# A change to a kernel

A Trainium2 kernel in raw Bass. Each change is traced through the code before it is run; then its result is given, and at the end why.

## The inputs

From the reference program:

~~~python
D_MODEL = 1024
BATCH = 1
SEQ = 512
DEPTH = 2
GRID_W = 64
CTX_LEN = 256
EXPAND = 2
D_INNER = EXPAND * D_MODEL
HG_HEAD_DIM = 128
HG_HEADS = D_INNER // HG_HEAD_DIM
HG_STREAMS = 5
FT_GROUPS = 8
FT_GROUP_DIM = D_INNER // FT_GROUPS
CHUNK = 64
N_MIXERS = 2
N_HGRN = (DEPTH + 1) // 2
N_FOURIER = DEPTH // 2
EPS = 1e-6
DEPTH_2 = 1
N_META = 16
D_RNN = 1024
N_RNN_HEADS = 4
RNN_HEAD_DIM = D_RNN // N_RNN_HEADS
RNN_CONV_WIDTH = 4
RG_LRU_C = 8.0
D_CONV = 1024
CONV_WIDTH = 31
D_FF = 2816
FFN_RESIDUAL_WEIGHT = 0.5
IN_SIZES = (D_RNN, D_RNN, D_CONV, D_CONV, D_MODEL, D_MODEL)
IN_TOTAL = sum(IN_SIZES)
IN_SPLITS = tuple(int(v) for v in np.cumsum(IN_SIZES)[:-1])
_drawn_inputs = setup_inputs
def setup_inputs(seed=0):
    out = dict(first_inputs(seed))
    for name, value in second_inputs(seed + 1).items():
        if name != "x":
            out[name + "_2"] = value
    return out
def setup_inputs(seed=0):
    import zlib
    import numpy as np
    out = dict(_drawn_inputs(seed))
    spreads = {}
    factors = {'ctx': 7.924,
     'c_ctx': 8.0,
     'ada_b': 4.779,
     'norm_g': 3.14,
     'hg_lb_logits': 6.511,
     'hg_norm_g': 4.358,
     'ffn1_norm_2': 6.461,
     'mix_norm_2': 6.388,
     'b_in_2': 9.824,
     'rnn_conv_b_2': 12.127,
     'rg_b_a_2': 61.123,
     'rg_b_x_2': 49.451,
     'conv_dw_b_2': 64.0,
     'conv_ln_g_2': 61.368,
     'conv_ln_b_2': 200.0,
     'conv_b_proj_2': 200.0,
     'ffn2_norm_2': 21.987,
     'final_norm_2': 21.067}
    for name, (base, spread) in spreads.items():
        noise = np.random.default_rng([zlib.crc32(name.encode()), seed]).standard_normal(out[name].shape)
        drawn = base * np.exp(spread * noise) if base else spread * noise
        out[name] = __import__('jax').numpy.asarray(drawn.astype(out[name].dtype))
    for name, factor in factors.items():
        out[name] = (out[name] * factor).astype(out[name].dtype)
    return out
~~~

## The kernel

This version passes the check below. Parts that the changes do not touch are left out, as marked.

~~~python
from contextlib import ExitStack
import numpy as np
import concourse.bass as bass
from concourse import mybir
F32 = mybir.dt.float32
F32R = mybir.dt.float32r
I32 = mybir.dt.int32
ALU = mybir.AluOpType
ACT = mybir.ActivationFunctionType
ds = bass.ds
P = 128
D = 1024
KD = D // P
E = 2048
HEADS = E // P
T = 512
TT = T // P
TC = 256
CT = TC // P
TA = TC + T
AT = TA // P
GROUPS = 8
META = 16
TM = META + T
HALF = TM // 2
DFF = 2816
FT = DFF // P
FF_GROUPS = (8, 8, 6)
IN_HALVES = ("f2c",)
LAG = 4
DW = 31
RW = 4
EARLY = 4
Z_BANK = 2
BLOCKS_TO_FT = HEADS * 6 + 2 * KD
BLOCKS_TO_OUT = BLOCKS_TO_FT + 4 * GROUPS
OUT_ORDER = [BLOCKS_TO_OUT + 2 * m + n for n in range(2) for m in range(EARLY)]
LATE = 2
EPS = 1e-6
LEVELS = 7
BLK = KD * P
# ... lines 42 to 47 stand in the diff
          ("dw", DW * KD), ("dwb", KD), ("ln_g", KD), ("ln_b", KD), ("cpb", KD), ("ffn2_g", KD),
          ("out_g", KD)]
VEC = {}
_at = 0
for _n, _s in _sizes:
    VEC[_n] = _at
    _at += _s
NVEC = _at
PER = {"head": 18 + 2 * (KD - 1), "mix": 74}
WIDE = (0, 1, 2, 3, 4, 5, 7, 8, 10, 11, 12, 13)
RG_A, RG_X = 6, 9
YA_BANK = (0, 2, 4, 5)
ORDER = ((0, 1, 2, 3, 4), (1, 0, 5, 4, 3))
class Own:
    def __init__(self, eng, sem):
        self.eng, self.sem, self.base, self.i, self.per, self.n = eng, sem, 0, 0, 0, 0
    def mark(self, instruction):
        instruction.then_inc(self.sem, 1)
        self.n += 1
    def wait(self, lag=0):
        self.eng.wait_ge(self.sem, self.i * self.per + self.base + self.n - lag)
    def link(self, instruction):
        self.mark(instruction)
        self.wait()
    def enter(self, i, per):
        self.base += self.n
        self.n, self.i, self.per = 0, i, per
    def leave(self, trips):
        assert self.n == self.per, f"{self.sem.name}: {self.n} signals an iteration, not {self.per}"
        self.base += trips * self.per
        self.n, self.i, self.per = 0, 0, 0
class Region:
    def __init__(self, nc, start):
        self.nc, self.at, self.start = nc, start, start
    def take(self, name, shape, dt=F32):
        size = int(np.prod(shape[1:])) * 4
        tensor = self.nc.alloc_sbuf_tensor_at(name, shape, dt, offset=self.at)
        self.at += (size + 31) // 32 * 32
        return tensor
    def over(self):
        return Region(self.nc, self.at)
def woven(t, at, size, n, first):
    wide = t.shape[2]
    step = n + (wide if first == 0 else -wide)
    return bass.AP(t, at + first * wide, [[2 * wide, P], [2 * n, size // (2 * n)], [step, 2], [1, n]])
def both(t, size, n, half):
    wide = t.shape[2]
    step = wide + (n if half == 0 else -n)
    return bass.AP(t, half * n, [[2 * wide, P], [step, 2], [2 * n, size // (2 * n)], [1, n]])
def paired(a, b, n):
    (wide, _), (step, m) = a.ap
    return bass.AP(a.tensor, a.offset, [[wide, P], [b.offset - a.offset, 2], [step, m], [0, n]])
def halves(ap):
    return ap.rearrange("p (a b) -> p a b", a=2)
def program(nc, wts, ada_in, gate_in, x_in, ctx_in, meta_in, vec_in, mask_in, ident_in, dft_in, chan_in, out):
    nblocks = wts.shape[0]
    with ExitStack() as top:
        def sem(name):
            return top.enter_context(nc.semaphore(name))
        g = Region(nc, (nc.sbuf_base + 63) // 64 * 64)
        w_raw = g.take("w_raw", [P, 2, BLK])
        w_hi = g.take("w_hi", [P, 2, BLK], F32R)
        w_lo = g.take("w_lo", [P, 2, BLK], F32R)
        vec = g.take("vec", [P, NVEC])
        ones_d = g.take("ones_d", [P, P])
        ones_h = g.take("ones_h", [P, P])
        ident = g.take("ident", [P, P])
        eps = g.take("eps", [P, 1])
        zero = g.take("zero", [P, 1])
        tiny = g.take("tiny", [P, 1])
        eps_sq = g.take("eps_sq", [P, 1])
        unused, warm = g.take("unused", [P, 1]), g.take("warm", [P, 1])
        ada0 = g.take("ada0", [P, 16, 2])
        ada1 = g.take("ada1", [P, 16, 2])
        gates = g.take("gates", [P, 16, 2])
        scale = g.take("scale", [P, 3, KD])
        csil = g.take("csil", [P, KD, 2])
        lbt = g.take("lbt", [P, 6, 2 * HEADS])
        rgc = g.take("rgc", [P, 8, KD])
        r = g.over()
# ... lines 128 to 142 left out
        q_st = h.take("q_st", [P, T])
# ... lines 144 to 147 left out
        Q = h.take("Q", [P, 2, T])
        K = h.take("K", [P, 2, TA])
        K_now = h.take("K_now", [P, 2, T])
        ksum = h.take("ksum", [P, T])
# ... lines 152 to 157 left out
        masks = h.take("masks", [P, LEVELS + 1, P], I32)
# ... lines 159 to 189 left out
        assert b.at <= r.at
# ... lines 191 to 212 left out
        ps = top.enter_context(nc.psum_tensor("ps", [P, 8, T], F32))
# ... lines 214 to 254 left out
        for f_ in ("f1", "f2"):
            sems = {k: sem(f"{f_}_{k}") for k in ("scaled", "gate", "up", "product", "hi", "lo")}
            ffn |= {f"{f_}{c}": (sems, n_ * 8) for n_, c in enumerate("abc")}
# ... lines 258 to 270 left out
        def tree(l):
            if l == 0:
                return f_st[:]
            at = TA - (TA >> (l - 1))
            return f_tree[:, :, at:at + (TA >> l)]
# ... lines 276 to 296 left out
        def _(sp):
            sp.dma_start(vec[:], vec_in).then_inc(vec_in_s, 16)
            for n, (dst, a, b_) in enumerate(ADA_LOADS):
# ... lines 300 to 315 left out
            for n, b_ in enumerate(OUT_ORDER):
# ... lines 317 to 325 left out
            for n in range(2 * KD):
                half, k = divmod(n, KD)
                c = slice(half * HALF_T, (half + 1) * HALF_T)
# ... lines 329 to 332 left out
        def _(pool):
# ... lines 334 to 339 left out
            with pool.Fori(0, HEADS - 1) as i:
                pool.wait_ge(gates_ready, i + 1)
                for l in range(LEVELS):
                    if l:
                        pool.wait_ge(tree_grown, i * LEVELS + l)
# ... lines 345 to 351 left out
            for l in range(LEVELS):
                if l:
                    pool.wait_ge(tree_grown, (HEADS - 1) * LEVELS + l)
# ... lines 355 to 365 left out
        def _(pe):
            st = Stream()
            def three(outs, whi, wlo, xhi, xlo, start, stop):
                for n, (w, x) in enumerate(((whi, xhi), (whi, xlo), (wlo, xhi))):
# ... lines 370 to 377 left out
            def tiles(s, outs, xs, ks, start, stop, first=0):
                for n, k in enumerate(ks):
                    c = slice((first + n) * P, (first + n + 1) * P)
# ... lines 381 to 402 left out
            def tile_cols(t):
                return slice(t * P, (t + 1) * P)
# ... lines 405 to 409 left out
            for n, (raw_, a, b_) in enumerate(ADA_LOADS):
# ... lines 411 to 413 left out
                        mean(N0, T, st_sum[:, 0])
                    last = nc.tensor.matmul(ps[0:2, n], csil[:, k], raw_[:, :, k * P:(k + 1) * P],
                                            start=k == 0, stop=k == KD - 1)
                last.then_inc(ada_part, 1)
                if n == 1:
                    mean(N0C, TC, st_sum[:, 1], bank=5)
            pe.wait_ge(ident_in_s, 16)
            pe.wait_ge(ada_copied, 4)
            for m_ in range(16):
                last = nc.tensor.transpose(ps[:, 7, 2 * m_:2 * m_ + 2], ada_row[:, m_ // 4, tile_cols(m_ % 4)],
                                           ident[0:2, 0:2])
            last.then_inc(ada_done, 1)
            pe.wait_ge(N0C["root"], 1)
            def tile(t):
                return slice(t * P, (t + 1) * P)
            def as_cut(N, xs, earlier=0):
                def of(k):
                    pe.wait_ge(N["lo"], k + 1 + earlier)
                    return xs(k)
                return of
            def pe_head(i, j):
                def free(k):
                    pe.wait_ge(acc_free, i * 6 + (k + (1 if k else 0)))
                parts = iter([(k, n) for k in range(2 * EARLY) for n in range(2)])
                def begin_output():
                    k, n = next(parts)
                    xs = as_cut({"lo": y_cut}, whole(y_hi, y_lo))
                    if n == 0:
                        s = take(k)
                        if k < EARLY:
                            pe.wait_ge(acc_free, HEADS * 6 - 1 + k)
                    at, half = k // EARLY * KD, (KD - (LATE if k >= EARLY else 0)) // 2
                    last = tiles(k % 2, [ps[:, k % EARLY]], xs, range(at + half * n, at + half * (n + 1)),
                                 k < EARLY and n == 0, False, half * n)
                    if n:
                        last.then_inc(w_used[k % 2], 1)
                def project(k, part):
                    if i is None:
                        begin_output()
                        return
                    a, c = Z_BANK if k == 4 else k % 2, 2 + k % 2
                    if part == "a":
                        s = take(k)
                        free(k)
                        xs = whole(h_hi, h_lo)
                        tiles(s, [ps[:, a]], as_cut(N0, xs) if j is None and k == 0 else xs, range(4), True, False)
                    elif part == "b":
                        xs = whole(h_hi, h_lo)
                        last = tiles(k % 2, [ps[:, a]], as_cut(N0, xs) if j is None and k == 0 else xs,
                                     range(4, 8), False, True, 4)
                        if k in (0, 4):
                            last.then_inc(w_used[k % 2], 1)
                    elif part == "c":
                        xs = whole(hc_hi, hc_lo, 0, TC)
                        tiles(k % 2, [ps[:, c, 0:TC]], as_cut(N0C, xs) if j is None and k == 1 else xs,
                              range(8), True, True
                              ).then_inc(w_used[k % 2], 1)
                    else:
                        free(k)
                        pe.wait_ge(gate_used, i + 2)
                        nc.tensor.matmul(ps[:, c, 2:4], modulated[:, 0], ones_h[:, 0:2], start=True, stop=True)
                        s = take(k)
                        nc.tensor.matmul(ps[:, c, 0:2], modulated[:, 1], ones_h[:, 0:2], start=True, stop=True
                                         ).then_inc(w_used[s], 1)
                def dve(n):
                    pe.wait_ge(dve_scan, j * DVE_SCAN + n)
                def act(n):
                    pe.wait_ge(act_scan, (j + 1) * ACT_SCAN + n)
                def turn_v_next():
                    if i is None:
                        return
                    pe.wait_ge(acc_free, i * 6 + 6)
                    for n, t in enumerate(range(CT, AT)):
                        last = nc.tensor.transpose(ps[:, 6, tile(n)], v_st[:, tile(t)], ident[:])
                    if j is None:
                        last.then_inc(pe_scan, 1)
                def turn_v_context():
                    if j is None:
                        return
                    act(1)
# ... lines 494 to 506 stand in the diff
                        return
                    if l == 0:
                        pe.wait_ge(act_scan, j * ACT_SCAN + 7)
                    else:
# ... lines 511 to 518 stand in the diff
                def turn_k(g_):
                    if j is None:
                        return
                    pe.wait_ge(k_grown, j * LEVELS + LEVELS)
                    act(2 + g_)
                    for x, (n, d) in enumerate(steps(g_)):
                        last = nc.tensor.transpose(ps[:, 6, tile(x)], K[:, d, tile(ORDER[d][n])], ident[:])
                    last.then_inc(pe_scan, 1)
                def outer(g_):
                    if j is None:
                        return
                    act(3 + g_)
                    dve((7, 8, 9)[g_])
                    for x, (n, d) in enumerate(steps(g_)):
                        last = nc.tensor.matmul(ps[:, 4 + g_ % 2, tile(x)], KT[:, x], V[:, ORDER[d][n]],
                                                start=True, stop=True)
                    last.then_inc(pe_scan, 1)
                def output():
                    if j is None:
                        return
                    dve(11)
                    for t in range(TT):
                        o = ps[:, 7, tile(t)]
                        nc.tensor.matmul(o, V[:, CT + t], ST[:, t], start=True, stop=False)
                        nc.tensor.matmul(o, states[:, 1 + t, 0], Q[:, 0, tile(t)], start=False, stop=False)
                        last = nc.tensor.matmul(o, states[:, 4 - t, 1], Q[:, 1, tile(t)], start=False, stop=True)
                    last.then_inc(pe_scan, 1)
                def norm():
                    if j is None:
                        return
                    act(6)
                    nc.tensor.matmul(ps[:, 5], ones_h[:], osq[:], start=True, stop=True).then_inc(pe_scan, 1)
                project(0, "a"); project(0, "b"); diagonal(); level(0)
                project(1, "a"); level(1); turn_v_context(); project(1, "b"); level(2)
                project(1, "c"); level(3); project(2, "a"); level(4); project(2, "b"); level(5)
                project(2, "c"); level(6); project(3, "a"); turn_k(0); project(3, "b"); outer(0)
                turn_k(1); project(3, "c"); outer(1); turn_k(2); project(4, "a"); outer(2)
                project(4, "b"); output(); project(5, "ada"); turn_v_next(); norm()
                if i is None:
                    begin_output()
                    begin_output()
            st.enter(0, 6)
            pe_head(0, None)
            st.leave(1)
            with hinted(pe, 0, HEADS - 1) as j:
                st.enter(j, 6)
                pe_head(j + 1, j)
            st.leave(HEADS - 1)
            st.enter(0, 2 * EARLY)
            pe_head(None, HEADS - 1)
            st.leave(1)
            pe.wait_ge(kept_s, EARLY)
            for n in range(LATE):
                t = HEADS - LATE + n
                pe.wait_ge(y_cut, t + 1)
                for k in range(EARLY):
                    last = three([ps[:, k]], kept_hi[:, k, n * P:(n + 1) * P], kept_lo[:, k, n * P:(n + 1) * P],
                                 [y_hi[:, t]], [y_lo[:, t]], False, n == LATE - 1)
                    if n == LATE - 1:
                        last.then_inc(early_done, 1)
            def residual(R, trips, nb, xs, n, nk=KD, done=0):
                with hinted(pe, 0, trips) as i:
                    st.enter(i, 2 * nb)
                    for a in range(2):
                        o = bank2(2 * a) if n == TM else [ps[:, 2 * a]]
                        for q in range(nb):
                            s = take(a * nb + q)
                            if q == 0:
                                pe.wait_ge(R["res"], i * 2 + (done + a + 1))
                            tiles(s, o, xs, range(q * KD, q * KD + nk), q == 0, q == nb - 1
                                  ).then_inc(w_used[s], 1)
                st.leave(trips)
            for i in range((KD - EARLY) // 2):
                st.enter(0, 4)
                for a in range(2):
                    for q in range(2):
                        s = take(a * 2 + q)
                        if q == 0:
                            pe.wait_ge(RC["res"], (3, 5, 7, 8)[i * 2 + a])
                        tiles(s, [ps[:, 2 * a]], whole(y_hi, y_lo), range(q * KD, (q + 1) * KD), q == 0, q == 1
# ... lines 599 to 610 left out
            def over_tokens(c):
                pe.wait_ge(dft_split["dve"], 1)
                pe.wait_ge(dve_ft, c * 2 + 2)
                for t in range(TT):
                    part, m_ = divmod(t, FOLD)
                    o, at = ((ps[:, 6, 0:BF], slice(0, BF)), (ps[:, 7, 0:HALF_T], slice(HALF_T, T)))[part]
                    last = three([o], t_hi[:, tile(t)], t_lo[:, tile(t)],
                                 [F_hi[:, m_, at]], [F_lo[:, m_, at]], m_ == 0, m_ == FOLD - 1)
# ... lines 619 to 709 left out
            def half_of(hi, lo, half, n):
                c = slice(TM - n + half * (n // 2), TM - n + (half + 1) * (n // 2))
# ... lines 712 to 792 left out
            def rnn_out(ks, aside=None):
                st.enter(0, len(ks))
                for n, k in enumerate(ks):
# ... lines 796 to 846 left out
        def _(act):
# ... lines 848 to 909 left out
            def act_head(i, j, f):
# ... lines 911 to 932 left out
                def stage(k):
# ... lines 934 to 938 left out
                    if k == 0:
                        if j is not None:
                            pe(2)
                        run(q_st[:], a, ACT.Silu).then_inc(acc_free, 1)
                    elif k < 3:
                        if j is not None:
                            dve(1)
                            act.wait_ge(tree_grown, j * LEVELS + 1)
# ... lines 947 to 965 left out
                def weave(l):
# ... lines 967 to 970 left out
                    else:
                        act.wait_ge(k_grown, j * LEVELS + l)
                    if l > 1:
                        pe((3, 4, 6, 7, 8)[l - 2])
                    run(K_now[:, l % 2], woven(K, TC, T, 2 ** l, 0), ACT.Copy).then_inc(k_woven, 1)
# ... lines 976 to 1134 left out
            def raw_residual(R, N, blocks, src, hi, gain, sq):
                st.enter(0, sum(blocks))
                done = 0
                for m_, nb in enumerate(blocks):
# ... lines 1139 to 1279 left out
                act.wait_ge(ln_norm, k + 1)
                run(cv[:, k], cv[:, k], ACT.Silu, bias=col("ln_b", k)).then_inc(ln_silu, 1)
                act.wait_ge(ln_silu, k + 1)
                run(n_hi[:, k, 0:T], cv[:, k], ACT.Copy).then_inc(ln_hi, 1)
            st.leave(1)
            with hinted(act, 0, KD // 2) as i:
                st.enter(i, 2)
                for a in range(2):
                    after(a)
                    act.wait_ge(mg_sum, i * 2 + (a + 1))
                    run(row(mg_hi, i * 2 + a), mt[:, a], ACT.Copy).then_inc(mg_hi_s, 1)
            st.leave(KD // 2)
            raw_residual(RM, NF2, (1,) * KD, lambda m_: row(hb, m_)[:, META:TM], lambda m_: row(n_hi, m_)[:, META:TM],
                         lambda m_: col("ffn2_g", m_), n2["sq"][:, 0, 0:T])
            fetch_root()
            root(NF2, ps[:, 6], rate2[:, 0:T])
            feed_forward(("f2a", "f2b", "f2c"), RD2, T, True, sg, hid, hid_hi, lambda: None)
            fetch_root()
            half_square(RD2, T, 0, 0)
            half_square(RD2, T, 1, 0)
            half_square(RD2, T, 0, 1)
            half_root(NOUT, T, 0)
            half_square(RD2, T, 1, 1)
            half_root(NOUT, T, 1)
        @block.vector
        def _(dve):
            st = Stream()
            own = Own(dve, own_s["dve"])
            v = nc.vector
            tt, ts, stt = v.tensor_tensor, v.tensor_scalar, v.scalar_tensor_tensor
            def cut(k, n=BLK):
                s, use = st.slot(k)
                dve.wait_ge(hi_ready[s], use + 1)
                tt(w_lo[:, s, 0:n], w_raw[:, s, 0:n], w_hi[:, s, 0:n].bitcast(F32), ALU.subtract
                   ).then_inc(lo_ready[s], 1)
            def after(k, n=BLK):
                cut(k + 2, n)
            def sum_squares(R, n, acc, sq):
                for k in range(n):
                    dve.wait_ge(R["sq"], k + 1)
                    if k:
                        dve.wait_ge(R["add"], k)
                        tt(acc, acc, sq(k), ALU.add).then_inc(R["add"], 1)
                    else:
                        v.tensor_copy(acc, sq(k)).then_inc(R["add"], 1)
            def norm_apply(N, src, gain, shift, tmp, rt_, hi, lo):
                dve.wait_ge(N["root"], 1)
                own.link(v.reciprocal(rt_, rt_))
                for k in range(KD + 1):
                    if k < KD:
                        if k > 1:
                            dve.wait_ge(N["lo"], k - 1)
                        stt(tmp(k), src(k), gain(k), rt_, ALU.mult, ALU.mult).then_inc(N["tmp"], 1)
                    if k:
                        dve.wait_ge(N["hi"], k)
                        stt(lo(k - 1), tmp(k - 1), shift(k - 1), hi(k - 1).bitcast(F32), ALU.add, ALU.subtract
                            ).then_inc(N["lo"], 1)
            def open_sums(R, acc, sq):
                v.memset(acc, 0.0).then_inc(R["add"], 1)
                v.memset(sq, 0.0).then_inc(R["sq"], 1)
            def add_square(R, m_, acc, sq):
                dve.wait_ge(R["sq"], m_ + 1)
                dve.wait_ge(R["add"], m_ + 1)
                tt(acc, acc, sq, ALU.add).then_inc(R["add"], 1)
            def close_sums(R, N, acc, sq):
                dve.wait_ge(R["sq"], KD + 1)
                dve.wait_ge(R["add"], KD + 1)
                tt(acc, acc, sq, ALU.add).then_inc(N["sum"], 1)
            for s in range(2):
                dve.sem_inc(lo_ready[s], 1)
            for R in (RC, RF, RM, RD1, RD2, *RP.values()):
                dve.sem_inc(R["res"], 2)
            dve.sem_inc(dve_ft, 1)
            dve.sem_inc(YA["res"], 2)
            for tag in ("f1a", "f2a"):
                dve.sem_inc(ffn[tag][0]["scaled"], 1)
                dve.sem_inc(ffn[tag][0]["up"], 1)
                dve.sem_inc(ffn[tag][0]["lo"], 1)
            v.memset(ones_d[:], 1.0 / D)
            v.memset(ones_h[:], 1.0 / P)
# ... lines 1360 to 1365 stand in the diff
            own.link(tt(lbt[:, 0], lb[:, 0], lb[:, 1], ALU.max))
            tt(lbt[:, 1:3], lb, lbt[:, 0:1].broadcast_to([P, 2, 2 * HEADS]), ALU.subtract).then_inc(consts_set, 1)
            lam = vec[:, VEC["lam"]:VEC["lam"] + KD]
            own.link(ts(rgc[:, 0], lam, -1.0, None, ALU.mult))
            tt(rgc[:, 0], rgc[:, 0], lam, ALU.max).then_inc(consts_set, 1)
            dve.wait_ge(small["act"], 2)
            own.link(tt(lbt[:, 3], lbt[:, 1], lbt[:, 2], ALU.add))
            own.link(v.reciprocal(lbt[:, 3], lbt[:, 3]))
            own.link(tt(lbt[:, 4], lbt[:, 1], lbt[:, 3], ALU.mult))
            own.mark(ts(lbt[:, 5], lbt[:, 4], -1.0, 1.0, ALU.mult, ALU.add))
            dve.wait_ge(small["act"], 3)
            z, w, w2, p_ = rgc[:, 1], rgc[:, 2], rgc[:, 3], rgc[:, 4]
            own.link(ts(w, z, 2.0, None, ALU.add))
            own.link(v.reciprocal(w, w))
            own.link(tt(w, w, z, ALU.mult))
            own.link(tt(w2, w, w, ALU.mult))
            own.link(ts(p_, w2, 1.0 / 19, None, ALU.mult))
            for n in range(17, 1, -2):
                own.link(stt(p_, p_, 1.0 / n, w2, ALU.add, ALU.mult))
            own.link(stt(p_, p_, 1.0, w, ALU.add, ALU.mult))
            own.link(ts(rgc[:, 5], lam, -1.0, 0.0, ALU.mult, ALU.max))
            own.link(stt(p_, p_, 2.0, rgc[:, 5], ALU.mult, ALU.add))
            ts(rgc[:, 6], p_, -8.0, None, ALU.mult)
            own.mark(ts(rgc[:, 7], p_, 8.0, None, ALU.mult))
            sum_squares(R0, KD, st_sum[:, 0], lambda k: st_tmp[:, k % 2])
            dve.wait_ge(R0["add"], KD)
            dve.sem_inc(N0["sum"], 1)
            sum_squares(R0C, KD, st_sum[:, 1, 0:TC], lambda k: st_tmpc[:, k % 2])
            dve.wait_ge(R0C["add"], KD)
            dve.sem_inc(N0C["sum"], 1)
            def over_root(N, x, rt_):
                dve.wait_ge(N["root"], 1)
                own.link(v.reciprocal(rt_, rt_))
                for k in range(KD):
                    tt(x[:, k], x[:, k], rt_, ALU.mult).then_inc(N["tmp"], 1)
            over_root(N0, x0, st_sq[:])
            cut(0)
            cut(1)
            over_root(N0C, xc, st_tmpc[:, 2])
            dve.wait_ge(ada_done, 1)
            own.link(tt(ada0[:, 0:16], ps[:, 7, 0:32].rearrange("p (m n) -> p m n", n=2),
                        vec[:, VEC["ada_b0"]:VEC["ada_b0"] + 16].unsqueeze(2).broadcast_to([P, 16, 2]), ALU.add))
            g0 = vec[:, VEC["norm_g0"]:VEC["norm_g0"] + KD]
            for n in range(2):
                own.mark(stt(scale[:, n], ada0[:, 8:16, n:n + 1].rearrange("p k n -> p (k n)"), 1.0, g0,
                             ALU.add, ALU.mult))
            own.wait()
            dve.sem_inc(ada_scaled, 1)
            def first_lo(N, x, n, tmp, hi, lo):
                for k in range(KD + 1):
                    if k < KD:
                        if k > 1:
                            dve.wait_ge(N["lo"], k - 1)
                        own.mark(ts(tmp(k), x[:, k], scale[:, n, k:k + 1], ada0[:, k, n:n + 1], ALU.mult, ALU.add))
                    if k:
                        own.wait(1 if k < KD else 0)
                        dve.wait_ge(N["hi"], k)
                        tt(lo(k - 1), tmp(k - 1), hi(k - 1).bitcast(F32), ALU.subtract).then_inc(N["lo"], 1)
            first_lo(N0, x0, 0, lambda k: st_tmp[:, k % 2], lambda k: h_hi[:, k], lambda k: h_lo[:, k])
            first_lo(N0C, xc, 1, lambda k: st_tmpc[:, k % 2], lambda k: hc_hi[:, k], lambda k: hc_lo[:, k])
            dve.wait_ge(const_in_s, 16)
            def dve_head(i, j, f):
                def pe(n):
                    dve.wait_ge(pe_scan, j * PE_SCAN + n)
                def mine(n):
                    dve.wait_ge(dve_scan, j * DVE_SCAN + n)
                def next_block(k):
                    if i is not None:
                        after(k)
                def early_after(k):
                    if i is not None:
                        return
                    if EARLY <= k + 2 < 2 * EARLY:
                        s, use = st.slot(k + 2)
                        dve.wait_ge(kept_s, k + 3 - EARLY)
                        tt(kept_lo[:, k + 2 - EARLY], w_raw[:, s, BLK - LATE * P:BLK],
                           kept_hi[:, k + 2 - EARLY].bitcast(F32), ALU.subtract)
                    cut(k + 2)
                def modulation():
                    if i is None:
# ... lines 1446 to 1450 left out
                    for n in range(KD):
                        for a, raw in enumerate((gate_raw[:], w_raw[:, s])):
# ... lines 1453 to 1462 left out
                def prepare():
# ... lines 1464 to 1474 left out
                    tt(Q[:], q_st[:].unsqueeze(1).broadcast_to([P, 2, T]), f_st[:, :, TC:TA], ALU.mult)
                    own.wait()
                    tt(ksum[:], K[:, 0, TC:TA], K[:, 1, TC:TA], ALU.add).then_inc(gates_ready, 1)
# ... lines 1478 to 1484 left out
                def merge(l):
# ... lines 1486 to 1490 left out
                    else:
                        dve.wait_ge(tree_grown, j * LEVELS + l)
# ... lines 1493 to 1496 left out
                    dve.wait_ge(k_woven, j * LEVELS + (l + 1))
                    grow(K, 0, TA, 0).then_inc(k_grown, 1)
                    if l == 0:
                        place(LEVELS, 4)
# ... lines 1501 to 1504 left out
                    last = grow(Q, TC, T, 1)
                    last.then_inc(dve_scan, 1)
                    place(l, 5 - l % 2, l == LEVELS - 1)
                def passed(g_):
                    pe((12, 14, 16)[g_])
                    if g_ == 0:
                        dve.wait_ge(tree_grown, j * LEVELS + LEVELS)
                    whole_tile = tree(LEVELS)
                    acc = ps[:, 4 + g_ % 2].rearrange("p (x c) -> p x c", c=P)
                    for x, n in enumerate(range(2 * g_, min(2 * g_ + 2, 5))):
# ... lines 1515 to 1757 left out
            def raw_residual(R, N, blocks, bank, src, factor, gain, hi, lo, add):
                st.enter(0, sum(blocks))
                done = 0
                for m_, nb in enumerate(blocks):
# ... lines 1762 to 1804 left out
            def feed_forward(tags, last_R, N, n, last, rate_, gated, product, hi, lo, meanwhile):
# ... lines 1806 to 1825 left out
                for tag, count in zip(tags, FF_GROUPS):
                    S, before = ffn[tag]
                    early = 0 if before else len(meanwhile)
                    for n_, aside in enumerate(meanwhile[0:early]):
# ... lines 1830 to 1847 left out
            def half_sum(R, N, n, a, half):
                c = slice(half * (n // 2), (half + 1) * (n // 2))
# ... lines 1850 to 1853 left out
            def half_inverse(N, n, half):
                c = slice(half * (n // 2), (half + 1) * (n // 2))
# ... lines 1856 to 2057 left out
            def finished(half, ks):
                c, x = slice(half * HALF_T, (half + 1) * HALF_T), META + half * HALF_T
# ... lines 2060 to 2082 left out
def _blocks(w, ks=None):
# ... lines 2084 to 2086 left out
    groups, at = [], 0
    for n in ks or (KD,) * (k // KD):
        part = tiles[:, :, at:at + n]
# ... lines 2090 to 2092 left out
        at += n
    return groups
def _stream(i):
# ... lines 2096 to 2110 left out
    def feed_forward(name):
        gu, down = _blocks(i[name + "_w_gu_2"][0])[0], _blocks(i[name + "_w_down_2"][0], FF_GROUPS)
        blocks, at = [], 0
        for n, d in zip(FF_GROUPS, down):
            for j in range(at, at + n):
                blocks += [gu[j], gu[FT + j]]
            blocks += list(d)
            at += n
# ... lines 2119 to 2152 left out
def _tables():
    s, t = np.arange(P)[:, None], np.arange(P)[None, :]
    masks = [(s // (2 * n) == t // (2 * n)) & (s // n != t // n) for n in (2 ** l for l in range(LEVELS))]
# ... lines 2156 to 2164 left out
    return masks, np.eye(P, dtype=np.float32), np.ascontiguousarray(seq), np.ascontiguousarray(chan)
# ... lines 2166 to 2182 left out
~~~

## The check

Each version is built for the chip and then run in the instruction-level simulator with its race detector on. The run must end, and the outputs must be finite and agree with the reference within bounds. A version can fail by a data race, a semaphore race, a deadlock, NaN or inf, wrong values, a read of memory that it has not written, or a refusal by the build. The simulator fills memory that was never written with NaN and refuses most reads of bytes that still belong to an earlier tile.

## Change 1, to the kernel above

~~~diff
--- before.py
+++ after.py
@@ -42,6 +42,7 @@
 BF = 258
 HALF_T = T // 2
 FOLD = TT // 2
+HALF_TILE = P // 2
 _sizes = [("c", 2 * KD), ("ada_b0", 16), ("gate_b", 16), ("ada_b1", 16), ("norm_g0", KD), ("norm_g1", KD),
           ("lb", 2 * 2 * HEADS), ("hg_g", 1), ("final_g", KD), ("ffn1_g", KD), ("mix_g", KD),
           ("b_in", 48), ("rw", RW * KD), ("rb", KD), ("b_a", KD), ("b_x", KD), ("lam", KD),
@@ -494,13 +495,16 @@
                     for t in range(CT):
                         last = nc.tensor.transpose(ps[:, 6, tile(t)], v_st[:, tile(t)], ident[:])
                     last.then_inc(pe_scan, 1)
+                def half_tiles(t):
+                    return [slice(t * P + x * HALF_TILE, t * P + (x + 1) * HALF_TILE) for x in range(2)]
                 def diagonal():
                     if j is None:
                         return
                     pe.wait_ge(gates_ready, j + 1)
                     for t in range(TT):
-                        last = nc.tensor.matmul(ps[:, 4, tile(t)], ksum[:, tile(t)], q_st[:, tile(t)],
-                                                start=True, stop=True)
+                        for x, c in enumerate(half_tiles(t)):
+                            last = nc.tensor.matmul(ps[x * HALF_TILE:(x + 1) * HALF_TILE, 4, c], ksum[:, c], q_st[:, c],
+                                                    start=True, stop=True)
                     last.then_inc(pe_scan, 1)
                 def level(l):
                     if j is None:
@@ -511,8 +515,12 @@
                         dve(l)
                     pe.wait_ge(k_woven, j * LEVELS + (l + 1))
                     for t in range(TT):
-                        last = nc.tensor.matmul(ps[:, 5 - l % 2, tile(t)], K_now[:, l % 2, tile(t)],
-                                                woven(Q, t * P, P, 2 ** l, 1), start=True, stop=True)
+                        cs = half_tiles(t)
+                        for x, keys in enumerate(cs):
+                            at = cs[1 - x] if l == LEVELS - 1 else keys
+                            queries = Q[:, x, at] if l == LEVELS - 1 else woven(Q, at.start, HALF_TILE, 2 ** l, 1)
+                            last = nc.tensor.matmul(ps[x * HALF_TILE:(x + 1) * HALF_TILE, 5 - l % 2, at],
+                                                    K_now[:, l % 2, keys], queries, start=True, stop=True)
                     last.then_inc(pe_scan, 1)
                 def steps(g_):
                     return [(n, d) for n in range(2 * g_, min(2 * g_ + 2, 5)) for d in range(2)]
@@ -1360,6 +1368,7 @@
             v.memset(eps[:], EPS)
             v.memset(tiny[:], 2.0 ** -100)
             v.memset(eps_sq[:], EPS * EPS)
+            v.memset(ps[:, 4:6], 0.0)
             v.memset(zero[:], 0.0).then_inc(consts_set, 1)
             dve.wait_ge(vec_in_s, 16)
             lb = vec[:, VEC["lb"]:VEC["lb"] + 4 * HEADS].rearrange("p (n c) -> p n c", n=2)
~~~

### Trace

1. The hunks in order.
- Hunk 1 adds `HALF_TILE = P // 2` = 64.
- Hunk 2 adds `half_tiles(t)` and splits each `diagonal()` matmul in two: PSUM bank 4, partitions 0:64 or 64:128, 64 columns each; reads `ksum`, `q_st`; semaphores `gates_ready`, `pe_scan`.
- Hunk 3 splits each `level(l)` matmul in two: bank `5 - l % 2`, same partition halves; reads `K_now`, `Q`; level 6 takes a plain `Q[:, x, at]` slice; semaphores `k_woven`, `pe_scan`.
- Hunk 4 adds the VectorE line `v.memset(ps[:, 4:6], 0.0)` on banks 4 and 5 ahead of the `consts_set` increment.

2. `diagonal()` by hand. t=0: x=0 writes `ps[0:64, 4, 0:64]` from `ksum[:, 0:64]` and `q_st[:, 0:64]`; x=1 writes `ps[64:128, 4, 64:128]`. t=2: columns 256:320 and 320:384. t=3: 384:448 and 448:512. These are the two diagonal 64×64 blocks of each old 128×128 result, with equal values. The consumer is `place(LEVELS, 4)`, and the eighth mask is built in left-out lines; its shape is not printed.

3. Is each operand legal? The stationary is [128, 64], the moving operand [128, 64], the output 64 partitions by 64 fp32 columns inside one bank. The Trainium skill, "TensorE: Matmul & The Clock Gate", states that the column tile position follows the output's start partition at 0/32/64/96; 0 and 64 qualify. Both operands start at SBUF partition 0 with K=128, so both halves use the same row tile and differ only in column tile, on disjoint partitions. `ksum`, `q_st`, `Q`, `K_now` are taken with the default F32.

4. Does the second `start=True` damage the first half? It clears written-bits, not data, for its own quadrants (2-3 for x=1), and every matmul has `start=True, stop=True`, so nothing accumulates.

5. Levels 0 to 5. `woven(Q, at, 64, n, 1)` has `wide` = 512, step n − 512, offset at + 512, dims `[2n, 64 // 2n], [step, 2], [1, n]`. l=0, t=0, x=0: n=1, 32 pairs; elements Q[1][0], Q[0][1], Q[1][2], …: 64 columns. l=3, t=1, x=1: at=192, n=8, 4 groups, Q[1][192:200], Q[0][200:208], … up to 256. l=5, t=3, x=1: at=448, n=32, count 1, Q[1][448:480] then Q[0][480:512]. Highest flat offset is 448+512+31 = 991 < 1024. The mask `(s // (2 * n) == t // (2 * n)) & (s // n != t // n)` needs key and query in one block of 2n ≤ 64, so every kept entry lies in a block that is written. The weave restarts at a multiple of 64, so it matches the old pattern column for column.

6. Level 6, n=64. The old `woven(Q, t*P, 128, 64, 1)` gave Q[1] for columns 0:64 and Q[0] for 64:128 of the tile. The mask keeps keys and queries in opposite halves. New x=0: keys 0:64, `at` = 64:128, `Q[:, 0, at]`, output `ps[0:64, 5, 64:128]`: Q[0], as before. x=1: keys 64:128, `at` = 0:64, `Q[:, 1, at]`: Q[1], as before. Bank `5 - 6 % 2` = 5 agrees with `place(l, 5 - l % 2, ...)`. The old code already used a count of 1 in the second dim at l=6, and at l=5 the new division is 64 // 64 = 1, not 0.

7. Semaphore counts. `last.then_inc(pe_scan, 1)` still fires once per call, on the final of 8 matmuls rather than 4. The same TensorE page states that matmuls complete in program order, so the increment covers all eight. No wait is removed.

8. Are unwritten blocks read? The body of `place` is left out; if it reads whole tiles, the skipped blocks hold earlier contents. The memset initialises both banks entirely, and afterwards, until the last head is done, they receive only matmul results: `mean(..., bank=5)` over `TC` = 256 columns, scores, `outer`, `norm`. For j=0, bank 5 columns 256:512 off-diagonal are written by the memset alone before level 6, which explains its purpose. Stale values are finite, and `masks` are I32 zeros there. PE-write to DVE-read ordering for old contents is unchanged.

9. Is the memset ordered against TensorE's first writes into banks 4 and 5? Its output is fp32, legal for a VectorE PSUM write. The first printed TensorE writers are `ps[0:2, n]` in the `ADA_LOADS` loop (`ada_copied` is awaited at 4, pointing to banks 0-3), `mean(N0, ...)` with an unprinted default bank, and `mean(N0C, ..., bank=5)`. The body of `mean` is left out, but it consumes `st_sum`, and VectorE releases it with `dve.wait_ge(R0["add"], KD)` then `dve.sem_inc(N0["sum"], 1)`, and likewise for `N0C`. Those waits are met by increments attached to VectorE instructions issued after the memset. Before them stand `v.memset(zero[:], 0.0).then_inc(consts_set, 1)` and a chain of `own.link` waits. The neighbouring `v.memset(ones_d[:], ...)` and `ones_h` carry no increment either and reach TensorE by this chain. The Trainium skill, "PSUM — Partial Sum Buffer", states that the VectorE queue is strict FIFO, and warns that a sequencer increment is no completion signal; here each `sem_inc` follows a wait on an engine-attached increment of a later instruction. Whether the length of `ADA_LOADS` reaches bank 4 is not printed; the transposes index `ada_row[:, m_ // 4]` over 4 rows, matching four loads.

10. Does ScalarE touch banks 4-5 early? Its opening lines are left out. Any read there follows a TensorE result, which step 9 places behind the memset. VectorE's own later reads in `place` come after many `own.link` waits. Zeros left in the banks do not disturb later groups, which open with `start=True`.

11. Weighing. Steps 5 and 6 show the kept entries unchanged, step 7 keeps every count, step 3 finds the half-partition outputs legal. No printed line leads to a fault. The riskiest new access is the memset of banks 4-5 against the first `mean` matmul into bank 5; the line expected to close it is `dve.wait_ge(R0C["add"], KD)` ahead of `dve.sem_inc(N0C["sum"], 1)`. Residual risk sits in the unprinted `place` and `mean`. The forecast is that the version passes.

Verdict before the run: it passes the check (chance of passing: 80 in 100).

### Result

The version passed the check. It also gave the right result on a Trainium2 chip.

## Why change 1 passed

A near version read memory that it had not written, or went out of bounds:

~~~text
RuntimeError: Attempt to read data for psum tensor ps (id: 1) accessed memory that's partially uninitialized
~~~

From that version to this one:

~~~diff
--- before.py
+++ after.py
@@ -1369,4 +1369,5 @@
             v.memset(tiny[:], 2.0 ** -100)
             v.memset(eps_sq[:], EPS * EPS)
+            v.memset(ps[:, 4:6], 0.0)
             v.memset(zero[:], 0.0).then_inc(consts_set, 1)
             dve.wait_ge(vec_in_s, 16)
~~~

The split matmuls no longer cover whole tiles. `diagonal()` and levels 0 to 5 write only `ps[0:64, ·, t*128 : t*128+64]` and `ps[64:128, ·, t*128+64 : t*128+128]`; level 6 writes only the two opposite blocks, in bank 5. Half of each 128×128 tile is skipped where the old matmul filled it. The reader, likely `place(LEVELS, 4)` or `place(l, 5 - l % 2, ...)`, has its body left out; the message does not name the instruction.

The deciding rule is the checker's, stated by the message: a read of `ps` that is "partially uninitialized" is refused. The near version lacks only `v.memset(ps[:, 4:6], 0.0)`, which writes all of banks 4 and 5 at the start. On the first head the off-diagonal blocks of bank 4 and columns 256:512 of bank 5 (the `bank=5` mean covers `TC` = 256) have no other printed writer before `diagonal()` and `level(0)`; the default bank of `mean(N0, ...)` is not printed.

The kept values stay right because `s // (2 * n) == t // (2 * n)` with 2n ≤ 64 lies inside written blocks, and level 6 pairs `Q[:, x, at]` with the opposite half. The Trainium skill, "PSUM — Partial Sum Buffer", states that PSUM data persists from the previous kernel within a process and that the first kernel of a fresh process reads 0.0, so on a chip the skipped blocks could hold leftovers; that version on a chip is not run.

The trace in hindsight. Step 8 decided it: it named the memset as the only early writer of bank 5's off-diagonal blocks in columns 256:512 and left bank 4 unnamed; the near version's message confirms that some block of `ps` has no other writer, without naming the bank; steps 5 and 6 secured the values. One figure is false: step 5, "Highest flat offset is 448+512+31 = 991". At l=0, t=3, x=1 the last Q[1] element is 448+512+31·2 = 1022, still below 1024. Step 8's "masks are I32 zeros there" is printed in `_tables` for the seven level masks but not for the eighth, and how `place` applies them is left out; step 9's ordering rested on the left-out body of `mean` and a guessed length of `ADA_LOADS`; the pass settles both for this run.

To carry over. When a matmul is narrowed to write only part of a PSUM tile, list the skipped partition and column blocks and find who writes them before the first read on the first trip, even where a mask discards them.
